# A change to a kernel

A Trainium2 kernel in raw Bass. Each change is traced through the code before it is run; then its result is given, and at the end why.

## The inputs

From the reference program:

~~~python
D_MODEL = 1024
BATCH = 1
SEQ = 1024
DEPTH = 2
CHUNK = 64
N_MIXERS = 2
POOL_WINDOWS = (2, 4, 8, 16)
N_POOL_GROUPS = len(POOL_WINDOWS)
POOL_GROUP = D_MODEL // N_POOL_GROUPS
N_HEADS = 8
HEAD_DIM = D_MODEL // N_HEADS
CONV_WIDTH = 4
D_FF = 4 * D_MODEL
RMS_EPS = 1e-6
PROJ_WIDTH = 4 * D_MODEL + 2 * N_HEADS
N_POOL_LAYERS = (DEPTH + 1) // 2
N_MLSTM_LAYERS = DEPTH // 2
kernel_name = "hybrid_pool_mlstm_sandwich_trunk"
_drawn_inputs = setup_inputs
def setup_inputs(seed: int = 0) -> dict:
    key = jax.random.key(seed)
    ks = jax.random.split(key, 20)
    nrm = jax.random.normal
    f32 = jnp.float32
    x = nrm(ks[0], (BATCH, SEQ, D_MODEL), f32)
    mix_pre_g = 1.0 + 0.02 * nrm(ks[1], (DEPTH, D_MODEL), f32)
    mix_post_g = 1.0 + 0.02 * nrm(ks[2], (DEPTH, D_MODEL), f32)
    ffn_pre_g = 1.0 + 0.02 * nrm(ks[3], (DEPTH, D_MODEL), f32)
    ffn_post_g = 1.0 + 0.02 * nrm(ks[4], (DEPTH, D_MODEL), f32)
    pool_w = nrm(ks[5], (N_POOL_LAYERS, N_POOL_GROUPS, POOL_GROUP, POOL_GROUP), f32) * POOL_GROUP ** -0.5
    pool_b = 0.02 * nrm(ks[6], (N_POOL_LAYERS, D_MODEL), f32)
    pool_scale = 1.0 + 0.1 * nrm(ks[7], (N_POOL_LAYERS, D_MODEL), f32)
    mlstm_w_in = nrm(ks[8], (N_MLSTM_LAYERS, D_MODEL, PROJ_WIDTH), f32) * D_MODEL ** -0.5
    mlstm_conv_w = nrm(ks[9], (N_MLSTM_LAYERS, CONV_WIDTH, 2 * D_MODEL), f32) * CONV_WIDTH ** -0.5
    mlstm_conv_b = 0.02 * nrm(ks[10], (N_MLSTM_LAYERS, 2 * D_MODEL), f32)
    mlstm_i_bias = 0.1 * nrm(ks[11], (N_MLSTM_LAYERS, N_HEADS), f32)
    mlstm_f_bias = (jnp.linspace(3.0, 6.0, N_HEADS, dtype=f32)[None, :]
                    + 0.1 * nrm(ks[12], (N_MLSTM_LAYERS, N_HEADS), f32))
    mlstm_head_norm_w = 1.0 + 0.02 * nrm(ks[13], (N_MLSTM_LAYERS, D_MODEL), f32)
    mlstm_w_out = nrm(ks[14], (N_MLSTM_LAYERS, D_MODEL, D_MODEL), f32) * D_MODEL ** -0.5
    mlp_w1 = nrm(ks[15], (DEPTH, D_MODEL, D_FF), f32) * D_MODEL ** -0.5
    mlp_w2 = nrm(ks[16], (DEPTH, D_FF, D_MODEL), f32) * D_FF ** -0.5
    return {"x": x, "mix_pre_g": mix_pre_g, "mix_post_g": mix_post_g,
            "ffn_pre_g": ffn_pre_g, "ffn_post_g": ffn_post_g,
            "pool_w": pool_w, "pool_b": pool_b, "pool_scale": pool_scale,
            "mlstm_w_in": mlstm_w_in, "mlstm_conv_w": mlstm_conv_w, "mlstm_conv_b": mlstm_conv_b,
            "mlstm_i_bias": mlstm_i_bias, "mlstm_f_bias": mlstm_f_bias,
            "mlstm_head_norm_w": mlstm_head_norm_w, "mlstm_w_out": mlstm_w_out,
            "mlp_w1": mlp_w1, "mlp_w2": mlp_w2}
def setup_inputs(seed=0):
    import zlib
    import numpy as np
    out = dict(_drawn_inputs(seed))
    spreads = {}
    factors = {'mix_post_g': 2.89,
     'ffn_pre_g': 9.132,
     'ffn_post_g': 8.855,
     'mlstm_conv_b': 8.0,
     'mlstm_i_bias': 64.0,
     'mlstm_head_norm_w': 26.815}
    for name, (base, spread) in spreads.items():
        noise = np.random.default_rng([zlib.crc32(name.encode()), seed]).standard_normal(out[name].shape)
        drawn = base * np.exp(spread * noise) if base else spread * noise
        out[name] = __import__('jax').numpy.asarray(drawn.astype(out[name].dtype))
    for name, factor in factors.items():
        out[name] = (out[name] * factor).astype(out[name].dtype)
    return out
~~~

## The kernel

This version passes the check below. Parts that the changes do not touch are left out, as marked.

~~~python
from contextlib import ExitStack
import numpy as np
import concourse.bass as bass
from concourse import mybir
ALU = mybir.AluOpType
ACT = mybir.ActivationFunctionType
F32 = mybir.dt.float32
F32R = mybir.dt.float32r
RADD = bass.bass_isa.ReduceOp.add
P = 128
D = 1024
SEQ = 1024
# ... lines 13 to 16 left out
HEADS = 8
HEAD_DIM = D // HEADS
TAPS = 4
LC = 128
CPH = T // LC
# ... lines 22 to 28 left out
FT = 4
# ... lines 30 to 67 left out
V_MIX_PRE, V_MIX_POST, V_FFN_PRE, V_FFN_POST = 0, 16, 32, 48
V_POOL_B, V_POOL_S = 64, 72
V_CONV_W, V_CONV_B = 80, 144
V_HEAD_NORM, V_GATE_B = 160, 168
VECS = 169
# ... lines 73 to 82 left out
def heads_out(j):
    return j // FT - 1 if j > FT and j % FT == 1 else None
# ... lines 85 to 88 left out
def plan():
# ... lines 90 to 161 left out
    project_out(STEPS // FT - 1)
# ... lines 163 to 170 left out
class OwnSteps:
    def __init__(self, engine, sem):
        self.engine, self.sem, self.n = engine, sem, 0
# ... lines 174 to 179 left out
    def finish(self, ins):
        self.end(self.begin(ins))
def build(nc, x_in, x_tokens, weights, w_first, w_second, vecs_in, consts_in, bands_in, out):
# ... lines 183 to 190 left out
    with ExitStack() as ctx:
# ... lines 192 to 201 left out
        vecs = sb("vecs", [P, VECS])
# ... lines 203 to 219 left out
        with ExitStack() as arena:
            def sb1(name, shape, dt=F32):
                return arena.enter_context(nc.sbuf_tensor(name, shape, dt))
            XQ_HI, XQ_LO = {}, {}
            for q in ("11", "21", "22", "12"):
                XQ_HI[q] = sb1(f"x{q}_hi", [P, 4, T], F32R)
                XQ_LO[q] = sb1(f"x{q}_lo", [P, 4, T], F32R)
# ... lines 227 to 239 left out
            hid_hi = sb1("hid_hi", [P, FT, T], F32R)
            hid_lo = sb1("hid_lo", [P, FT, T], F32R)
            relu_sq = sb1("relu_sq", [P, T])
            craw = sb1("craw", [P, 2, HALO + T])
            taps = sb1("taps", [P, 2 * HEADS, HALO])
            win = sb1("win", [P, 2, HALO + T])
            qT = sb1("qT", [P, 2, T])
            kT = sb1("kT", [P, T])
            vT = sb1("vT", [P, T])
            oT = sb1("oT", [P, 2, T])
            mx_b = sb1("mx_b", [P, 2, T])
            inter_b = sb1("inter_b", [P, 2, T])
            qs = sb1("qs", [P, T])
            kw = sb1("kw", [P, T])
            v_tok = sb1("v_tok", [P, CPH, HEAD_DIM + 1])
            prob = sb1("prob", [P, T])
            hnorm = sb1("hnorm", [P, T])
            state = sb1("state", [P, HEADS, HEAD_DIM + 1])
            mid = sb1("mid", [P, CPH - 1, HEAD_DIM + 1])
            rows = sb1("rows", [P, T])
            cols = sb1("cols", [P, 2, CPH, P])
# ... lines 261 to 266 stand in the diff
                w2[q] = arena.enter_context(nc.sbuf_tensor(f"w2_{q}", [P, PAIRS, T], F32))
            h_hi = arena.enter_context(nc.sbuf_tensor("h_hi", [P, H_RING, T], F32R))
            h_lo = arena.enter_context(nc.sbuf_tensor("h_lo", [P, H_RING, T], F32R))
            arena.enter_context(nc.sbuf_tensor("not_used", [P, 10 * T], F32))
            h_raw = arena.enter_context(nc.sbuf_tensor("h_raw", [P, H_RAW, T], F32))
        with ExitStack() as arena:
            end_sq = arena.enter_context(nc.sbuf_tensor("end_sq", [P, KT, T], F32))
            x_last = arena.enter_context(nc.sbuf_tensor("x_last", [P, KT, T], F32))
        def XH(half, k):
            return XQ_HI[f"{k // 4 + 1}{half + 1}"][:, k % 4, :]
        def XL(half, k):
            return XQ_LO[f"{k // 4 + 1}{half + 1}"][:, k % 4, :]
        def h_slot(n):
            if n < EARLY:
                return early_h[:, 2 * n, :], early_h[:, 2 * n + 1, :]
            return h_hi[:, n % H_RING, :], h_lo[:, n % H_RING, :]
        def pair_raw(i):
# ... lines 284 to 288 left out
        ones_row = relu_sq
        squares = [qs[:, :], vT[:, :], kT[:, :], oT[:, 0, :], oT[:, 1, :], hnorm[:, :],
# ... lines 291 to 302 left out
        bank = [psum(f"bank{i}", [P, T]) for i in range(BANKS)]
        core = [psum(f"core{i}", [P, T]) for i in range(4)]
        eight = bank + core
# ... lines 306 to 336 left out
        evac_s = {"dve": sem("evac_dve"), "act": sem("evac_act")}
        hid_ready = sem("hidden_ready")
# ... lines 339 to 408 left out
        state_ready = sem("state_ready")
        num_done = sem("numerators_done")
        ssq_ready = sem("head_ssq_ready")
# ... lines 412 to 439 left out
        def window_bank(half, k):
            if half == 0:
                return core[k % 3]
            return (core[0], core[1], core[2], bank[0], bank[1], bank[2], core[0], core[1])[k]
        def evacuated(eng, key):
            who, count = EVAC[GROUPS[key]]
            eng.wait_ge(evac_s[who], count)
# ... lines 447 to 455 left out
        def pair_banks(i):
            return core[0:3] if i % 2 else bank[0:3]
# ... lines 458 to 483 left out
        FIRST_SLOTS = {
# ... lines 485 to 487 left out
            "add": {4: (0, 1), 5: (2,), 6: (3, 4), 7: (5, 6), 8: (7,)},
# ... lines 489 to 494 left out
        def lstm_slots(b):
            return {
# ... lines 497 to 501 left out
                "add": {b + 10 + i: ks for i, ks in enumerate(SIX)},
# ... lines 503 to 509 left out
        SECOND_SLOTS = {
# ... lines 511 to 517 left out
            "add": {at + 2: (k,) for k, at in enumerate(RESIDUAL_AT)},
# ... lines 519 to 618 left out
        def _(pe):
# ... lines 620 to 622 left out
            def bank_free(g):
                if g >= BANKS:
                    who, count = EVAC[g - BANKS]
                    pe.wait_ge(evac_s[who], count)
# ... lines 627 to 629 left out
            def sum_squares(n, tiles=range(KT), o=None, order=tuple(range(KT))):
                for k in tiles:
                    at = KT * FOREGROUND.index(n) + order.index(k)
                    pe.wait_ge(sq_ready, at + 1)
                    nc.tensor.matmul((o or core[3])[:, :], ones[:, :], (end_sq[:, k, :] if n == NORMS - 1 else squares[k]),
# ... lines 635 to 649 left out
            def sum_added():
                pe.wait_ge(sq_added, KT - 1)
                nc.tensor.matmul(core[3][:, :], ones[:, :], squares[KT - 1], start=True, stop=True).then_inc(sq_summed, 1)
# ... lines 653 to 683 left out
            def second_product(n0, g0, tile0):
                split_ready(n0)
                for ks in (range(FT - 1), [FT - 1]):
                    for d in range(2):
# ... lines 688 to 690 left out
                        for k in ks:
                            if d == 0:
                                pe.wait_ge(hid_ready, tile0 + k + 1)
                            c = block_row(n0) + k * 2 * P + d * P
                            a, b = w_hi[:, c:c + P], w_lo[:, c:c + P]
                            nc.tensor.matmul(o, a, hid_hi[:, k, :], start=(k == 0), stop=False)
                            nc.tensor.matmul(o, a, hid_lo[:, k, :], start=False, stop=False)
                            last = nc.tensor.matmul(o, b, hid_hi[:, k, :], start=False, stop=(k == FT - 1))
                        if k == FT - 1:
                            last.then_inc(group_done, 1)
                for b in range(1, OUT_BLOCKS):
                    split_ready(n0 + b)
                    for d in range(2):
                        g = g0 + 2 * b + d
                        bank_free(g)
                        three_passes(g, block_row(n0 + b), lambda k: k * 2 * P + d * P,
                                     lambda k: hid_hi[:, k, :], lambda k: hid_lo[:, k, :], range(FT))
            def plain_first(layer, half):
# ... lines 709 to 711 left out
                for f in range(PLAIN):
# ... lines 713 to 719 left out
                    else:
                        who, count = EVAC[(POOL_GROUPS if layer == 0 else POOL_GROUPS + LSTM_GROUPS) + m - BANKS]
                        pe.wait_ge(evac_s[who], count)
# ... lines 723 to 818 left out
            def second(layer):
                for n in range(STEPS2):
# ... lines 821 to 832 left out
                    for d in ds:
                        if first:
                            second_free(layer, kind, d)
                        o = second_bank(d) if plain else (bank if kind in ("P1", "P6", "P7") else core)[d]
# ... lines 837 to 845 left out
            def out_piece(g, d, ks):
# ... lines 847 to 851 left out
                for k in ks:
                    if d == 0:
                        pe.wait_ge(hid_ready, FT * g + k + 1)
                    c = block_row(n) + k * 2 * P + (d % 2) * P
                    a, b = w_hi[:, c:c + P], w_lo[:, c:c + P]
                    nc.tensor.matmul(o, a, hid_hi[:, k, :], start=(k == 0), stop=False)
                    nc.tensor.matmul(o, a, hid_lo[:, k, :], start=False, stop=False)
                    last = nc.tensor.matmul(o, b, hid_hi[:, k, :], start=False, stop=(k == FT - 1))
                if ks[-1] == FT - 1:
                    last.then_inc(group_done, 1)
            def last_head(j, g):
# ... lines 863 to 875 left out
                for d in range(4, KT):
                    out_piece(g, d, range(FT))
# ... lines 878 to 882 left out
            def turn_gates(half):
# ... lines 884 to 886 left out
                for c in range(CPH):
                    last = nc.tensor.transpose(core[3][:, c * P:(c + 1) * P], rows[:, c * LC:(c + 1) * LC], ident)
                last.then_inc(gate_cols, 1)
            def turn(j):
                pe.wait_ge(qk_ready, 2 * (j + 1))
                evacuated(pe, ("head", j, 2))
                if j:
                    pe.wait_ge(gated_ready, j)
                    pe.wait_ge(state_ready, j)
                    pe.wait_ge(hnorm_ready, j)
                for c in range(CPH):
                    s = slice(c * LC, (c + 1) * LC)
                    nc.tensor.transpose(core[0][:, s], kT[:, s], ident)
                for c in range(CPH):
                    s = slice(c * LC, (c + 1) * LC)
                    nc.tensor.transpose(core[1][:, s], vT[:, s], ident)
                for c in range(CPH):
                    s = slice(c * LC, (c + 1) * LC)
                    last = nc.tensor.matmul(core[2][:, s], kT[:, s], qT[:, j % 2, s], start=True, stop=True)
                last.then_inc(turned, 1)
            W = HEAD_DIM + 1
            def updates(j):
                pe.wait_ge(kw_ready, j + 1)
                pe.wait_ge(vtok_ready, j + 1)
                for c in range(CPH):
                    o = core[c // 2][:, (c % 2) * W:(c % 2 + 1) * W]
                    last = nc.tensor.matmul(o, kw[:, c * LC:(c + 1) * LC], v_tok[:, c, :], start=True, stop=True)
                last.then_inc(update_done, 1)
            def numerators(j):
# ... lines 916 to 918 left out
                for c in range(CPH):
                    s = slice(c * LC, (c + 1) * LC)
                    o = core[2 + c // 2][:, (c % 2) * W:(c % 2 + 1) * W]
# ... lines 922 to 927 left out
            def turn_back(j):
                pe.wait_ge(hnorm_ready, j + 1)
                pe.wait_ge(state_ready, j + 1)
                for c in range(CPH):
                    s = slice(c * LC, (c + 1) * LC)
                    last = nc.tensor.transpose(core[0][:, s], hnorm[:, s], ident)
                last.then_inc(hT_done, 1)
            def lstm():
                pe.wait_ge(vecs_in_s, 32)
                for j in range(STEPS):
                    half = j // HEADS
                    g = heads_out(j)
                    if g is not None:
                        second_product(BLOCK["out", g, 0], GROUPS["out", g, 0], FT * g)
# ... lines 942 to 956 left out
                last_head(STEPS - 1, STEPS // FT - 1)
            pe.wait_ge(consts_set, 3)
            keep_clock(core[3], 9)
# ... lines 960 to 997 left out
        def normed(eng, out, src, gain):
            return eng.scalar_tensor_tensor(out=out, in0=src, scalar=vecs[:, gain:gain + 1], in1=rstd[:, :],
                                            op0=ALU.mult, op1=ALU.mult)
# ... lines 1001 to 1014 left out
        def add_residual(eng, steps, low):
            (_, half), post, _, _ = CHAINS[0]
            eng.wait_ge(rstd_ready, NORM_POST[0] + 1)
            for k in range(KT):
                scaled = steps.begin(normed(eng, step_t[:, :], y[half][:, k, :], post + k))
                low(k)
                steps.end(scaled)
                if k == 0:
                    eng.wait_ge(x_first_landed, 16)
                eng.tensor_tensor(y[half][:, k, :], x_first[:, k, :], step_t[:, :], ALU.add).then_inc(xnew_ready, 1)
# ... lines 1025 to 1052 left out
        def _(act):
            steps = OwnSteps(act, act_own)
# ... lines 1055 to 1063 left out
            def root(n):
                src = tot
                if n in FOREGROUND:
                    act.wait_ge(sq_summed, SUMMED[n])
                    src = core[3] if n < NORMS - 1 else bank[0]
# ... lines 1069 to 1072 left out
                nc.scalar.activation(tot[:, :], src[:, :], ACT.Sqrt, bias=eps[:, :], scale=1.0 / D).then_inc(std_ready, 1)
# ... lines 1074 to 1119 left out
            def plain_out(layer, s):
# ... lines 1121 to 1137 left out
                steps.finish(nc.scalar.activation(h, h, ACT.Square))
# ... lines 1139 to 1168 left out
            def pairs_first(layer):
# ... lines 1170 to 1175 left out
                def squared(i, row):
                    h = y[i % 2][:, row, :]
                    steps.finish(nc.scalar.activation(h, h, ACT.Relu))
                    nc.scalar.activation(h, h, ACT.Square).then_inc(h_squared, 1)
                for c in range(total):
# ... lines 1181 to 1194 left out
                    if name == "P4":
                        steps.finish(nc.scalar.activation(y[i % 2][:, H_ROW["P2"], :], x[:, :], ACT.Relu))
# ... lines 1197 to 1256 left out
            def gates(half):
                t = [y[half][0:HEADS, i, :] for i in range(8)]
                act.wait_ge(gate_z, half + 1)
                steps.finish(nc.scalar.activation(t[2], t[1], ACT.Abs))
                steps.finish(nc.scalar.activation(t[3], t[2], ACT.Exp, scale=-1.0))
                nc.scalar.activation(t[4], t[3], ACT.Ln, bias=1.0).then_inc(gate_l, 1)
            def gate_weights(half):
# ... lines 1264 to 1269 left out
                nc.scalar.activation(rows[96:96 + HEADS, :], t[7], ACT.Exp, scale=-1.0).then_inc(gate_exp, 1)
                act.wait_ge(gate_exp, half + 1)
                act.dma_start(row_scratch[half, 0], t[3]).then_inc(rows_stored, 16)
                act.dma_start(row_scratch[half, 1], rows[64:64 + HEADS, :]).then_inc(rows_stored, 16)
            def tick(j, part):
                at = HEAD_BLOCKS * j + part
                chain_slot(3 if j < HEADS else 4, LSTM_SLOTS[3 if j < HEADS else 4], at)
            def out_copy(g, k):
                n = GROUPS["out", g, k]
                act.wait_ge(group_done, COUNT[n])
                nc.scalar.copy(y[g // 2][:, k, :], bank[n % BANKS][:, :]).then_inc(evac_s["act"], 1)
            def value_copy(j):
                act.wait_ge(group_done, COUNT[GROUPS["head", j, 2]])
                if j:
                    act.wait_ge(turned, j)
                nc.scalar.copy(vT[:, :], bank[GROUPS["head", j, 2] % BANKS][:, :]).then_inc(evac_s["act"], 1)
            def output_gate(j):
                act.wait_ge(group_done, COUNT[GROUPS["head", j, 3]])
# ... lines 1288 to 1294 stand in the diff
                    act.wait_ge(qs_ready, j - 1)
                    act.wait_ge(turned, j - 1)
                nc.scalar.activation(qT[:, j % 2, :], win[:, 0, HALO:], ACT.Silu).then_inc(qk_ready, 1)
            def keys(j):
                act.wait_ge(conv_ready, 2 * j + 2)
                nc.scalar.activation(kT[:, :], win[:, 1, HALO:], ACT.Silu).then_inc(qk_ready, 1)
            def first_head():
                split_hi(BLOCK["gate", 0] + 1)
                split_hi(BLOCK["head", 0, 0] + 1)
                gates(0)
                split_hi(BLOCK["head", 0, 1] + 1)
                conv_input(0, 0)
                conv_input(0, 1)
                split_hi(BLOCK["head", 0, 2] + 1)
                value_copy(0)
                split_hi(BLOCK["head", 0, 3] + 1)
                gate_weights(0)
# ... lines 1312 to 1315 left out
            def lstm():
                first_head()
                for j in range(1, STEPS + 1):
# ... lines 1319 to 1326 left out
                    if j == STEPS:
# ... lines 1328 to 1330 left out
                        split_hi(BLOCK["out", STEPS // FT - 1, 1])
                        steps.finish(nc.scalar.activation(ssq[:, 1, 0:1], eps[:, :], ACT.Sqrt))
                        head_norm(j - 1)
                        continue
                    if j % HEADS == 0:
                        split_hi(BLOCK["gate", half] + 1)
                    split_hi(BLOCK["head", j, 0] + 1)
                    if j % HEADS == 0:
                        gates(half)
                    if j % HEADS == 1:
                        act.wait_ge(rows_stored, 32 * (half + 1))
                        rows_to_all(j - 1)
                    tick(j - 1, 3)
                    split_hi(BLOCK["head", j, 1] + 1)
                    conv_input(j, 0)
                    by_tokens(j - 1)
                    decay_matrix(j - 1)
                    tick(j, 0)
                    query(j)
                    if j % HEADS:
                        rows_to_all(j)
                    tick(j, 1)
# ... lines 1353 to 1362 stand in the diff
                        gate_weights(half)
                g = STEPS // FT - 1
                for b in range(1, OUT_BLOCKS):
                    split_hi(BLOCK["out", g, b] + 1)
                for k in range(KT - 2):
                    post_square(5, k)
                split_hi(BLOCK["first", 1, 0, 1])
                for k in range(KT - 2, KT):
                    post_square(5, k)
            def conv_input(j, t):
                act.wait_ge(group_done, COUNT[GROUPS["head", j, t]])
                o = bank[GROUPS["head", j, t] % BANKS]
                tile, i = t * HEADS + j % HEADS, TAPS - 1
                if j:
                    act.wait_ge(conv_ready, 2 * j - 1 + t)
                    act.wait_ge(qk_ready, 2 * j - 1 + t)
                nc.scalar.activation(win[:, t, HALO:], o[:, :], ACT.Identity,
                                     bias=vecs[:, V_CONV_B + tile:V_CONV_B + tile + 1],
                                     scale=vecs[:, V_CONV_W + i * 2 * HEADS + tile:V_CONV_W + i * 2 * HEADS + tile + 1])
                nc.scalar.copy(craw[:, t, HALO:], o[:, :]).then_inc(evac_s["act"], 1)
            def rows_to_all(j):
                if j >= 2:
                    act.wait_ge(prob_ready, j - 1)
                    act.wait_ge(state_ready, j - 1)
# ... lines 1387 to 1400 left out
            def by_tokens(j):
# ... lines 1402 to 1406 left out
                for c in range(CPH):
                    s = slice(c * LC, (c + 1) * LC)
                    last = nc.scalar.activation(kw[:, s], core[0][:, s], ACT.Copy,
                                                scale=cols[:, h, c, 32 + head:33 + head])
                last.then_inc(kw_ready, 1)
                nc.scalar.copy(v_tok[:, :, 0:HEAD_DIM],
                               core[1][:, :].rearrange("p (c d) -> p c d", c=CPH)).then_inc(vtok_ready, 1)
            def head_squares(j):
                act.wait_ge(num_done, j + 1)
                if j:
                    act.wait_ge(hT_done, j)
                for c in range(CPH):
                    o = (c % 2) * (HEAD_DIM + 1)
                    last = nc.scalar.activation(hnorm[:, c * LC:(c + 1) * LC],
                                                core[2 + c // 2][:, o:o + HEAD_DIM], ACT.Square,
                                                accum_out=small[:, 0, c:c + 1])
                last.then_inc(ssq_ready, 1)
            def head_root(j):
                act.wait_ge(den_ready, j + 1)
                nc.scalar.activation(small[:, 6, :], small[:, 5, :], ACT.Sqrt, bias=eps[:, :],
                                     scale=1.0 / HEAD_DIM).then_inc(hstd_ready, 1)
            def head_norm(j):
                head_squares(j)
                head_root(j)
# ... lines 1431 to 1439 left out
            def token_square(half, c):
                i = half * CPH + c
                act.wait_ge(x_tok_s[i], 16)
                steps.finish(nc.scalar.activation(token_sq, x_tok(half, c), ACT.Square, accum_out=ssq[:, 0, i:i + 1]))
            def token_root(half):
                s = slice(half * CPH, (half + 1) * CPH)
                nc.scalar.activation(ssq[:, 1, s], ssq[:, 0, s], ACT.Sqrt, bias=eps[:, :],
                                     scale=1.0 / D).then_inc(tok_std, 1)
            def pooled_high(half, k):
                at = KT * half + k
                act.wait_ge(windows_done, at + 1)
                nc.scalar.activation(XH(half, k), window_bank(half, k)[:, :], ACT.Copy,
                                     scale=vecs[:, V_MIX_PRE + k:V_MIX_PRE + k + 1]).then_inc(pooled_hi, 1)
            def pool_out(half, k):
                g = GROUPS["pool", half, k]
                act.wait_ge(group_done, COUNT[g])
                nc.scalar.activation(y[half][:, k, :], bank[g % BANKS][:, :], ACT.Identity,
                                     bias=pool_bs[:, k:k + 1],
                                     scale=vecs[:, V_POOL_S + k:V_POOL_S + k + 1]).then_inc(evac_s["act"], 1)
            norms = [0, 1, 13]
            act.dma_start(vecs[:, :], vecs_in).then_inc(vecs_in_s, 16)
            act.dma_start(consts[:, :], consts_in).then_inc(vecs_in_s, 16)
            act.wait_ge(consts_set, 1)
            steps.finish(nc.scalar.activation(ssq[:, 1, 0:1], eps[:, :], ACT.Sqrt))
# ... lines 1464 to 1475 left out
            for k in range(KT):
                pool_out(0, k)
                act.wait_ge(evac_s["act"], EVAC[GROUPS["pool", 0, k]][1])
# ... lines 1479 to 1512 left out
        def _(dve):
            steps = OwnSteps(dve, dve_own)
            norms = [0, 1, 13]
            def split_lo(n):
# ... lines 1517 to 1521 left out
                dve.tensor_tensor(w_lo[:, s], raw[:, (n % RAW) * BLK:(n % RAW + 1) * BLK],
                                  w_hi[:, s].bitcast(F32), ALU.subtract).then_inc(lo_ready, 1)
# ... lines 1524 to 1526 left out
            def token_bands(half):
# ... lines 1528 to 1530 left out
                steps.finish(dve.reciprocal(rs[:, s], ssq[:, 1, s]))
                if half:
                    dve.wait_ge(windows_done, KT)
                for c in range(CPH):
                    i = half * CPH + c
                    r = rs[:, i:i + 1]
                    ins = dve.tensor_scalar(band[c], band_consts[:, 0:B_FIRST], r, None, ALU.mult)
                    if i == 0:
                        steps.finish(ins)
                        ins = dve.tensor_scalar(
                            band[c].rearrange("p (w n) -> p w n", w=NW)[:, :, 0:HALO],
                            band_consts[:, B_FIRST:BANDS].rearrange("p (w n) -> p w n", w=NW),
                            r, None, ALU.mult)
                    if i == CPH - 1:
                        dve.tensor_scalar(halo_band.rearrange("p (w n) -> p w n", w=NW),
                                          band_consts[:, 0:B_FIRST].rearrange("p (w n) -> p w n", w=NW)[:, :, P:SPAN],
                                          r, None, ALU.mult).then_inc(halo_ready, 1)
                    ins.then_inc(bands_ready, 1)
            def pooled_low(half, k):
                at = KT * half + k
                dve.wait_ge(pooled_hi, at + 1)
                dve.scalar_tensor_tensor(out=XL(half, k), in0=window_bank(half, k)[:, :],
                                         scalar=vecs[:, V_MIX_PRE + k:V_MIX_PRE + k + 1],
                                         in1=XH(half, k).bitcast(F32),
                                         op0=ALU.mult, op1=ALU.subtract).then_inc(pooled_ready, 1)
            def take_out(half, n0, g0, first):
                for b in range(OUT_BLOCKS):
                    if b or n0 != BLOCK["out", STEPS // FT - 1, 0]:
                        split_lo(n0 + b + 1)
                    for d in range(2):
# ... lines 1561 to 1565 left out
                        dve.wait_ge(evac_s["act"], EVAC[GROUPS["out", 2 * half, k]][1])
                        dve.tensor_tensor(y[half][:, k, :], bank[g % BANKS][:, :], y[half][:, k, :],
                                          ALU.add).then_inc(evac_s["dve"], 1)
            def chain_total(k, m):
# ... lines 1570 to 1574 left out
                dve.tensor_tensor(acc[:, :], sq[:, 0, :] if k == 1 else acc[:, :], sq[:, k % 2, :],
                                  ALU.add).then_inc(chain_sum, 1)
# ... lines 1577 to 1579 left out
            def chain_residual(chain, k):
                (_, half), post, _, _ = CHAINS[chain]
                at = KT * chain + k
                steps.finish(normed(dve, step_t[:, :], y[half][:, k, :], post + k))
                dve.wait_ge(xold_landed[at % 2], 16 * ((at - KT) // 2 + 1))
                dve.tensor_tensor(y[half][:, k, :], xold[:, at % 2, :], step_t[:, :], ALU.add).then_inc(xnew_ready, 1)
# ... lines 1586 to 1591 left out
            def chain_low(chain, k):
# ... lines 1593 to 1596 left out
                dve.tensor_tensor(XL(half, k), y[half][:, k, :], XH(half, k).bitcast(F32),
                                  ALU.subtract).then_inc(chain_lo, 1)
# ... lines 1599 to 1601 left out
            def chain_slot(chain, slots, at):
# ... lines 1603 to 1609 left out
                if pre is not None:
                    for k in slots["add"].get(at, ()):
# ... lines 1612 to 1624 left out
            def pair_sums(layer, i, which):
# ... lines 1626 to 1630 left out
                if which == 0:
                    if n:
                        dve.wait_ge(lo_ready, PAIR[n // PAIRS if i else layer - 1, (i - 1) % PAIRS, "P3"][0] + 1)
                    dve.tensor_tensor(s[S1], a[A21], a[A22], ALU.add).then_inc(sums_ready, 1)
                    dve.wait_ge(sums_ready, 4 * n + 1)
                    dve.tensor_tensor(s[S2], s[S1], a[A11], ALU.subtract).then_inc(sums_ready, 1)
                else:
                    dve.tensor_tensor(s[S3], a[A11], a[A21], ALU.subtract).then_inc(sums_ready, 1)
                    dve.wait_ge(sums_ready, 4 * n + 2)
                    dve.tensor_tensor(s[S4], a[A12], s[S2], ALU.subtract).then_inc(sums_ready, 1)
            def pair_lo(layer, c):
# ... lines 1642 to 1649 left out
                dve.tensor_tensor(w_lo[:, s], of, w_hi[:, s].bitcast(F32), ALU.subtract).then_inc(lo_ready, 1)
            def input_sum(layer, which):
                if which == 0:
                    dve.wait_ge(hn_ready, CHAIN["pool" if layer == 0 else "lstm", 1] + 1)
                    ins = dve.tensor_tensor(quad(0, 0), quad(1, 0), quad(0, 0), ALU.subtract)
                elif which == 1:
                    ins = dve.tensor_tensor(quad(1, 0), quad(1, 1), quad(1, 0), ALU.subtract)
                elif which == 2:
                    ins = dve.tensor_tensor(quad(1, 1), quad(1, 1), quad(0, 0), ALU.subtract)
                else:
                    ins = dve.tensor_tensor(quad(0, 1), quad(0, 1), quad(1, 1), ALU.subtract)
                ins.then_inc(t_sum, 1)
                dve.wait_ge(t_sum, 4 * layer + which + 1)
            def input_low(layer, which):
# ... lines 1664 to 1666 left out
                dve.tensor_tensor(whole(XQ_LO[name]), src, whole(XQ_HI[name]).bitcast(F32),
                                  ALU.subtract).then_inc(t_ready, 1)
            def plain_low(layer, f):
                dve.wait_ge(hp_hi_ready, layer * PLAIN + f + 1)
                dve.tensor_tensor(hp_lo[:, f, :], h_plain[:, f % 2, :], hp_hi[:, f, :].bitcast(F32),
                                  ALU.subtract).then_inc(hp_ready, 1)
# ... lines 1673 to 1693 left out
            def hidden_sums(layer, i):
# ... lines 1695 to 1697 left out
                dve.tensor_tensor(h[:, H_ROW["P5"], :], h[:, H12, :], h[:, H_ROW["P1"], :], ALU.subtract).then_inc(h_sums, 1)
                dve.tensor_tensor(h[:, H_ROW["P7"], :], h[:, H_ROW["P3"], :], h[:, H12, :], ALU.subtract).then_inc(h_sums, 1)
                dve.wait_ge(h_sums, 4 * n + 1)
                dve.tensor_tensor(h[:, H_ROW["P6"], :], h[:, H_ROW["P3"], :], h[:, H_ROW["P5"], :], ALU.subtract).then_inc(h_sums, 1)
                dve.wait_ge(h_sums, 4 * n + 3)
                dve.tensor_tensor(h[:, H_ROW["P4"], :], h[:, H_ROW["P2"], :], h[:, H_ROW["P6"], :], ALU.subtract).then_inc(h_sums, 1)
            def pairs_first(layer):
# ... lines 1705 to 1708 left out
                for c in range(total):
# ... lines 1710 to 1715 left out
                    if name == "P2":
                        dve.wait_ge(p1_copied, n + 1)
                        r = h[:, H_ROW["P1"], :]
                        dve.tensor_tensor(r, z[:, :], r, ALU.add).then_inc(c11_added, 1)
                    if name == "P7":
                        dve.wait_ge(p5_copied, n + 1)
                        r = h[:, H_ROW["P3"], :]
                        dve.tensor_tensor(r, x[:, :], r, ALU.add).then_inc(c22_added, 1)
                    if name == "P3":
                        dve.wait_ge(u2_copied, n + 1)
                        r = h[:, H12, :]
                        dve.tensor_tensor(r, yb[:, :], r, ALU.add).then_inc(c12_added, 1)
# ... lines 1728 to 1740 left out
            def hidden_lo(layer, n):
# ... lines 1742 to 1744 left out
                dve.tensor_tensor(lo, h_raw[:, at % H_RAW, :], hi.bitcast(F32), ALU.subtract).then_inc(h_lo_ready, 1)
            def second_sum(layer, n):
# ... lines 1747 to 1752 left out
                if kind == "P4":
                    dve.wait_ge(w2_landed[A21][i // W2_PER], 16 * (layer + 1))
                    dve.wait_ge(w2_landed[A22][i // W2_PER], 16 * (layer + 1))
                    ins = dve.tensor_tensor(a21, a21, a22, ALU.add)
                elif kind == "P6":
# ... lines 1758 to 1760 left out
                    ins = dve.tensor_tensor(a11, a21, a11, ALU.subtract)
                elif kind == "P7":
                    dve.wait_ge(w2_sums, sum_count(layer, "P6", i))
                    dve.wait_ge(lo_ready, STEP[layer, SECOND_ORDER.index("P4") * PAIRS + i][0] + 1)
                    ins = dve.tensor_tensor(a22, a22, a11, ALU.subtract)
                else:
                    dve.wait_ge(lo_ready, STEP[layer, PAIRS + i][0] + 1)
                    ins = dve.tensor_tensor(a12, a12, a11, ALU.subtract)
                ins.then_inc(w2_sums, 1)
            def second_lo(layer, n):
# ... lines 1771 to 1779 left out
                dve.tensor_tensor(w_lo[:, s], second_weight(n), w_hi[:, s].bitcast(F32), ALU.subtract).then_inc(lo_ready, 1)
            def second_add(layer, n):
# ... lines 1782 to 1784 left out
                if kind == "N1":
                    for at, d in enumerate(LAST_D):
                        bank_complete(dve, layer, kind, at, KT)
                        dve.tensor_tensor(y[1][:, d, :], second_bank(d)[:, :], y[1][:, d, :], ALU.add).then_inc(y_added, 1)
                    return
                if kind == "P7":
                    dve.wait_ge(y_added, ADDS * layer + ADD_END["P4"])
                    for d in range(4, KT):
                        dve.wait_ge(y_copied, COPIES * layer + d + 1)
                        dve.tensor_tensor(y[0][:, d, :], y[1][:, d, :], y[0][:, d, :], ALU.add).then_inc(y_added, 1)
# ... lines 1795 to 1802 left out
                o = core if kind in ("P2", "P4", "P5", "P3") else bank
                for d in range(4):
                    bank_complete(dve, layer, kind, d, 4)
                    dve.tensor_tensor(y[half][:, r + d, :], o[d][:, :], y[half][:, r + d, :], ALU.add).then_inc(y_added, 1)
# ... lines 1807 to 1819 left out
            def gates(half):
# ... lines 1821 to 1826 left out
                dve.tensor_scalar(t[1], o[fr:fr + HEADS, :], vecs[fr:fr + HEADS, bi:bi + 1], None,
                                  ALU.add).then_inc(gate_z, 1)
                steps.finish(dve.tensor_scalar(t[0], o[0:HEADS, :], vecs[0:HEADS, bi:bi + 1], None, ALU.add))
                dve.wait_ge(gate_z, half + 1)
                dve.sem_inc(evac_s["dve"], 1)
            def gate_chain(half, between):
                t = [y[half][0:HEADS, i, :] for i in range(8)]
                dve.wait_ge(gate_l, half + 1)
                steps.finish(dve.scalar_tensor_tensor(out=t[4], in0=t[1], scalar=0.0, in1=t[4],
                                                      op0=ALU.min, op1=ALU.subtract))
                for c in range(CPH):
                    s = slice(c * LC, (c + 1) * LC)
                    ins = dve.tensor_tensor_scan(t[2][:, s], zrow[:, :], t[4][:, s], 0.0, ALU.add, ALU.add)
                steps.finish(ins)
                steps.finish(dve.tensor_tensor(t[0], t[0], t[2], ALU.subtract))
                between()
                for c in range(CPH):
# ... lines 1844 to 1846 left out
                    steps.finish(dve.tensor_tensor_scan(t[3][:, s], zrow[:, :], t[0][:, s], m_run[:, i:i + 1],
                                                        ALU.add, ALU.max))
                    steps.finish(dve.tensor_tensor(m_run[:, i + 1:i + 2], t[3][:, e - 1:e], t[2][:, e - 1:e], ALU.add))
                    dve.tensor_scalar(t[5][:, s], t[3][:, s], -1.0, m_run[:, i:i + 1], ALU.mult, ALU.add)
                    ins = dve.tensor_scalar(t[6][:, s], t[0][:, s], t[3][:, e - 1:e], None, ALU.subtract)
                steps.finish(ins)
                dve.tensor_tensor(t[7], t[2], t[3], ALU.add).then_inc(gate_args, 1)
            def gate_tail(half):
# ... lines 1855 to 1857 left out
                steps.finish(dve.tensor_scalar(rows[32:32 + HEADS, :], t[6], KSCALE, None, ALU.mult))
                dve.sem_inc(gate_rows, 1)
            def gate_columns(half):
                dve.wait_ge(gate_cols, half + 1)
                dve.tensor_copy(cols[:, half, :, :].rearrange("p c r -> p (c r)"), core[3][:, :]).then_inc(gate_cols_ready, 1)
            def conv(j, t):
                tile = t * HEADS + j % HEADS
                src = craw[:, t, :]
                dve.wait_ge(evac_s["act"], EVAC[GROUPS["head", j, t]][1])
                steps.finish(dve.tensor_copy(src[:, 0:HALO], taps[:, tile, :]))
                dve.tensor_copy(taps[:, tile, :], src[:, T:T + HALO])
                dst = win[:, t, HALO:]
                for i in range(TAPS - 1):
                    lag = TAPS - 1 - i
                    w = vecs[:, V_CONV_W + i * 2 * HEADS + tile:V_CONV_W + i * 2 * HEADS + tile + 1]
                    ins = dve.scalar_tensor_tensor(out=dst, in0=src[:, HALO - lag:HALO + T - lag], scalar=w, in1=dst,
                                                   op0=ALU.mult, op1=ALU.add)
                    if i < TAPS - 2:
                        steps.finish(ins)
                ins.then_inc(conv_ready, 1)
            def probabilities(j):
# ... lines 1879 to 1881 left out
                    dve.wait_ge(num_done, j)
                dve.scalar_tensor_tensor(out=prob[:, :], in0=core[2][:, :], scalar=KSCALE, in1=mx_b[:, j % 2, :],
                                         op0=ALU.mult, op1=ALU.mult).then_inc(prob_ready, 1)
            def states(j):
                dve.wait_ge(update_done, j + 1)
                if j:
                    dve.wait_ge(num_done, j)
                for c in range(CPH - 1):
                    state_after(j, c).then_inc(mid_ready, 1)
                    dve.wait_ge(mid_ready, (CPH - 1) * j + c + 1)
            def state_after(j, c):
                o = core[c // 2][:, (c % 2) * (HEAD_DIM + 1):(c % 2 + 1) * (HEAD_DIM + 1)]
                e = (c + 1) * LC
                before = state[:, j % HEADS, :] if c == 0 else mid[:, c - 1, :]
                after = mid[:, c, :] if c < CPH - 1 else state[:, j % HEADS, :]
                return dve.scalar_tensor_tensor(out=after, in0=before, scalar=inter_b[:, j % 2, e - 1:e], in1=o,
                                                op0=ALU.mult, op1=ALU.add)
# ... lines 1899 to 1906 stand in the diff
                steps.finish(ins)
                steps.finish(dve.scalar_tensor_tensor(out=small[:, 2, :], in0=small[:, 1, :], scalar=-1.0,
# ... lines 1909 to 1916 stand in the diff
                steps.finish(dve.tensor_tensor(small[:, 7, :], small[:, 7, :], small[:, 4, :], ALU.mult))
                for c in range(CPH):
                    o = (c % 2) * (HEAD_DIM + 1)
                    ins = dve.tensor_scalar(hnorm[:, c * LC:(c + 1) * LC], core[2 + c // 2][:, o:o + HEAD_DIM],
                                            small[:, 7, c:c + 1], None, ALU.mult)
                ins.then_inc(hnorm_ready, 1)
            def gate_head(j):
# ... lines 1924 to 1936 stand in the diff
                dve.wait_ge(qk_ready, 2 * j + 1)
                if j:
                    dve.wait_ge(num_done, j)
                dve.tensor_tensor(qs[:, :], qT[:, j % 2, :], inter_b[:, j % 2, :], ALU.mult).then_inc(qs_ready, 1)
            def tick(j, part):
                at = HEAD_BLOCKS * j + part
                chain_slot(3 if j < HEADS else 4, LSTM_SLOTS[3 if j < HEADS else 4], at)
            def first_head():
                split_lo(BLOCK["gate", 0] + 1)
                gates(0)
                split_lo(BLOCK["head", 0, 0] + 1)
                split_lo(BLOCK["head", 0, 1] + 1)
                gate_chain(0, lambda: split_lo(BLOCK["head", 0, 2] + 1))
                split_lo(BLOCK["head", 0, 3] + 1)
                conv(0, 0)
                conv(0, 1)
                gate_tail(0)
                tick(0, 2)
            def lstm():
                dve.wait_ge(group_done, STEP[0, STEPS2 - 1][1])
                dve.memset(taps[:, :, :], 0.0)
# ... lines 1958 to 1963 stand in the diff
                for j in range(1, STEPS + 1):
                    half = j // HEADS
                    g = heads_out(j)
                    if g is not None:
                        take_out(g // 2, BLOCK["out", g, 0], GROUPS["out", g, 0], g % 2 == 0)
                    if j == STEPS:
                        tick(j - 1, 3)
                        probabilities(j - 1)
                        split_lo(BLOCK["out", STEPS // FT - 1, 1])
                        states(j - 1)
                        denominators(j - 1)
                        normalize(j - 1)
                        gate_head(j - 1)
                        continue
                    if j % HEADS == 0:
                        split_lo(BLOCK["gate", half] + 1)
                        gates(half)
                    split_lo(BLOCK["head", j, 0] + 1)
                    tick(j - 1, 3)
                    split_lo(BLOCK["head", j, 1] + 1)
                    conv(j, 0)
                    if j % HEADS == 1:
                        gate_columns(half)
                        rows_for(j - 1)
                    probabilities(j - 1)
                    tick(j, 0)
                    if j % HEADS == 0:
                        gate_chain(half, lambda: None)
                    states(j - 1)
                    tick(j, 1)
# ... lines 1994 to 2001 stand in the diff
                    gate_head(j - 1)
                    if j % HEADS == 0:
                        gate_tail(half)
                g = STEPS // FT - 1
                take_out(g // 2, BLOCK["out", g, 0], GROUPS["out", g, 0], g % 2 == 0)
                for k in range(KT - 3):
                    chain_total(k, CHAIN_SUMS[5])
                split_lo(BLOCK["first", 1, 0, 1])
                for k in range(KT - 3, KT):
                    chain_total(k, CHAIN_SUMS[5])
            dve.wait_ge(vecs_in_s, 32)
            dve.tensor_tensor(pool_bs[:, :], vecs[:, V_POOL_B:V_POOL_B + KT], vecs[:, V_POOL_S:V_POOL_S + KT],
                              ALU.mult).then_inc(bs_ready, 1)
            token_bands(0)
            for b in range(POOL_BLOCKS):
                split_lo(b)
            for k in range(KT):
                pooled_low(0, k)
            token_bands(1)
            for k in range(1, KT):
# ... lines 2022 to 2024 left out
                dve.tensor_tensor(squares[k], squares[k - 1], squares[k], ALU.add).then_inc(sq_added, 1)
# ... lines 2026 to 2030 left out
            add_residual(dve, steps, low)
# ... lines 2032 to 2035 left out
            for k in range(KT + 1):
                if k < KT:
                    normed(dve, y[0][:, k, :], y[0][:, k, :], V_FFN_PRE + k).then_inc(hn0_part, 1)
                if k:
                    dve.wait_ge(hn0_hi, k)
                    dve.wait_ge(hn0_part, k)
                    dve.tensor_tensor(XL(0, k - 1), y[0][:, k - 1, :],
                                      XH(0, k - 1).bitcast(F32), ALU.subtract).then_inc(hn0_tiles, 1)
# ... lines 2044 to 2053 left out
            dve.tensor_tensor(end_sq[:, 1, :], end_sq[:, 0, :], end_sq[:, 1, :], ALU.add).then_inc(end_sums, 1)
            dve.wait_ge(sq_ready, base + 8)
            dve.tensor_tensor(end_sq[:, 3, :], end_sq[:, 2, :], end_sq[:, 3, :], ALU.add).then_inc(end_sums, 1)
            dve.wait_ge(end_sums, 2)
            dve.tensor_tensor(end_sq[:, 3, :], end_sq[:, 1, :], end_sq[:, 3, :], ALU.add).then_inc(end_sums, 1)
# ... lines 2059 to 2062 left out
def kernel(x, mix_pre_g, mix_post_g, ffn_pre_g, ffn_post_g, pool_w, pool_b, pool_scale,
# ... lines 2064 to 2072 left out
    def first_pairs(w1):
        tiles = tiles_of(w1[:, PLAIN * P:], KT, P).reshape(PAIRS, 2, P, 2, FT * P)
        return tiles.transpose(0, 2, 1, 3, 4).reshape(PAIRS, P, 4 * FT * P)
# ... lines 2076 to 2086 left out
    outs = [tiles_of(w_out[0][g * FT * P:(g + 1) * FT * P], FT, 2 * P) for g in range(2)]
# ... lines 2088 to 2120 left out
~~~

## The check

Each version is built for the chip and then run in the instruction-level simulator with its race detector on. The run must end, and the outputs must be finite and agree with the reference within bounds. A version can fail by a data race, a semaphore race, a deadlock, NaN or inf, wrong values, a read of memory that it has not written, or a refusal by the build. The simulator fills memory that was never written with NaN and refuses most reads of bytes that still belong to an earlier tile.

## Change 1, to the kernel above

~~~diff
--- before.py
+++ after.py
@@ -261,6 +261,7 @@
             small = sb1("small", [P, 8, CPH])
             zrow = sb1("zrow", [HEADS, LC])
             m_run = sb1("m_run", [HEADS, STEPS])
+            half_norm = sb1("half_norm", [P, HEADS])
         with ExitStack() as arena:
             w2 = {}
             for q in (A11, A21, A22, A12):
@@ -1288,7 +1289,7 @@
                 if j >= 2:
                     act.wait_ge(gated_ready, j - 1)
                 nc.scalar.activation(oT[:, j % 2, :], bank[GROUPS["head", j, 3] % BANKS][:, :],
-                                     ACT.Sigmoid).then_inc(evac_s["act"], 1)
+                                     ACT.Tanh, scale=0.5).then_inc(evac_s["act"], 1)
             def query(j):
                 act.wait_ge(conv_ready, 2 * j + 1)
                 if j >= 2:
@@ -1353,10 +1354,9 @@
                     split_hi(BLOCK["head", j, 2] + 1)
                     conv_input(j, 1)
                     value_copy(j)
-                    head_squares(j - 1)
+                    head_norm(j - 1)
                     split_hi(BLOCK["head", j, 3] + 1)
                     keys(j)
-                    head_root(j - 1)
                     tick(j, 2)
                     output_gate(j)
                     if j % HEADS == 0:
@@ -1899,8 +1899,6 @@
             def denominators(j):
                 h, head = j // HEADS, j % HEADS
                 dve.wait_ge(num_done, j + 1)
-                state_after(j, CPH - 1).then_inc(state_ready, 1)
-                dve.wait_ge(ssq_ready, j + 1)
                 for b in range(2):
                     den = core[2 + b][:, 0:2 * (HEAD_DIM + 1)].rearrange("p (c w) -> p c w", c=2)[:, :, HEAD_DIM:HEAD_DIM + 1]
                     ins = dve.tensor_copy(small[:, 1, 2 * b:2 * b + 2].rearrange("p (c o) -> p c o", o=1), den)
@@ -1909,8 +1907,10 @@
                                                       in1=small[:, 1, :], op0=ALU.mult, op1=ALU.max))
                 steps.finish(dve.tensor_tensor(small[:, 3, :], small[:, 2, :], cols[:, h, :, 96 + head], ALU.max))
                 steps.finish(dve.reciprocal(small[:, 4, :], small[:, 3, :]))
+                dve.wait_ge(ssq_ready, j + 1)
                 steps.finish(dve.tensor_tensor(small[:, 1, :], small[:, 0, :], small[:, 4, :], ALU.mult))
                 dve.tensor_tensor(small[:, 5, :], small[:, 1, :], small[:, 4, :], ALU.mult).then_inc(den_ready, 1)
+                state_after(j, CPH - 1).then_inc(state_ready, 1)
             def normalize(j):
                 dve.wait_ge(hstd_ready, j + 1)
                 steps.finish(dve.reciprocal(small[:, 7, :], small[:, 6, :]))
@@ -1924,13 +1924,14 @@
                 k = j % HEADS
                 dve.wait_ge(hT_done, j + 1)
                 dve.wait_ge(evac_s["act"], EVAC[GROUPS["head", j, 3]][1])
-                steps.finish(dve.scalar_tensor_tensor(out=relu_sq[:, :], in0=core[0][:, :],
-                                                      scalar=vecs[:, V_HEAD_NORM + k:V_HEAD_NORM + k + 1],
-                                                      in1=oT[:, j % 2, :], op0=ALU.mult, op1=ALU.mult))
+                w = half_norm[:, k:k + 1]
+                steps.finish(dve.scalar_tensor_tensor(out=relu_sq[:, :], in0=oT[:, j % 2, :], scalar=1.0,
+                                                      in1=core[0][:, :], op0=ALU.add, op1=ALU.mult))
                 dve.sem_inc(gated_ready, 1)
-                steps.finish(dve.tensor_copy(hid_hi[:, j % FT, :], relu_sq[:, :]))
-                dve.tensor_tensor(hid_lo[:, j % FT, :], relu_sq[:, :], hid_hi[:, j % FT, :].bitcast(F32),
-                                  ALU.subtract).then_inc(hid_ready, 1)
+                steps.finish(dve.tensor_scalar(hid_hi[:, j % FT, :], relu_sq[:, :], w, None, ALU.mult))
+                dve.scalar_tensor_tensor(out=hid_lo[:, j % FT, :], in0=relu_sq[:, :], scalar=w,
+                                         in1=hid_hi[:, j % FT, :].bitcast(F32),
+                                         op0=ALU.mult, op1=ALU.subtract).then_inc(hid_ready, 1)
             def rows_for(j):
                 dve.wait_ge(bcast_landed[j % 2], 32 * (j // 2 + 1))
                 dve.tensor_tensor(mx_b[:, j % 2, :], mask, mx_b[:, j % 2, :], ALU.subtract).then_inc(mm_ready, 1)
@@ -1958,6 +1959,7 @@
                 dve.memset(zrow[:, :], 0.0)
                 dve.memset(m_run[:, 0:1], 0.0)
                 dve.memset(rows[:, :], 0.0)
+                dve.tensor_scalar(half_norm[:, :], vecs[:, V_HEAD_NORM:V_HEAD_NORM + HEADS], 0.5, None, ALU.mult)
                 dve.memset(state[:, :, :], 0.0)
                 steps.finish(dve.memset(v_tok[:, :, HEAD_DIM:], 1.0))
                 first_head()
@@ -1994,8 +1996,8 @@
                     split_lo(BLOCK["head", j, 2] + 1)
                     conv(j, 1)
                     denominators(j - 1)
+                    normalize(j - 1)
                     split_lo(BLOCK["head", j, 3] + 1)
-                    normalize(j - 1)
                     if j % HEADS:
                         rows_for(j)
                     tick(j, 2)
~~~

### Trace

1. The hunks, in diff order.
 - `half_norm = sb1("half_norm", [P, HEADS])`: new SBUF buffer, 32 bytes per partition, placed last in the first arena.
 - `output_gate`: Sigmoid becomes `ACT.Tanh, scale=0.5`, into `oT[:, j % 2, :]`.
 - ACT `lstm`: `head_norm(j - 1)` replaces `head_squares(j - 1)`, and the later `head_root(j - 1)` goes.
 - `denominators`: `state_after(...).then_inc(state_ready, 1)` moves to the end, and `dve.wait_ge(ssq_ready, j + 1)` moves past the two copies out of `core[2]` and `core[3]`.
 - `gate_head`: new arithmetic with `half_norm`, on `relu_sq`, `hid_hi`, `hid_lo`.
 - DVE `lstm` start: one `tensor_scalar` writes `half_norm`.
 - DVE loop: `normalize(j - 1)` moves before `split_lo(BLOCK["head", j, 3] + 1)`.

2. Does `half_norm` fit and stay intact? Growth is 32 bytes, after `m_run`, so no printed offset in its arena moves. Later arenas reuse this space. The write follows `dve.wait_ge(group_done, STEP[0, STEPS2 - 1][1])`, the same gate as the memsets beside it. Its last read is in `gate_head(15)`, shortly after the last use of nearby `small` in `normalize(15)`. Layer 1's loads into the other arenas are left out; no printed line overwrites it sooner.

3. Is `half_norm` written before `gate_head` reads it? The write has no increment of its own. Behind it on VectorE come `memset(state)` and `steps.finish(dve.memset(v_tok[:, :, HEAD_DIM:], 1.0))`. The Trainium skill's PSUM page gives VectorE a strict FIFO queue. The neighbouring `taps`, `zrow`, `m_run` and `rows` writes share that fence, and many finished operations precede `gate_head(0)` in the first loop trip. Its source `vecs` was waited for by `dve.wait_ge(vecs_in_s, 32)`. This closes.

4. Is the gate arithmetic right? The old value was `core[0] * g * sigmoid(z)`. With t = tanh(z/2), sigmoid(z) = 0.5 (1 + t). The new `relu_sq` is `(oT + 1) * core[0]`, and the scalar is `0.5 * g`. The high part is the rounded product, and the low part is `relu_sq * w - hid_hi`. The values agree apart from rounding.

5. Are the operands of `gate_head` legal, and are its releases in place? The first instruction has SBUF `oT` and PSUM `core[0]`: one PSUM tensor input. `w` is a `[P, 1]` scalar. `hid_hi` and `hid_lo` are still written as F32R, with the `.bitcast(F32)` read used elsewhere. `gated_ready` follows the finished instruction that reads `oT` and `core[0]`, which are the bytes `output_gate` and `turn` may next overwrite. `relu_sq` is read later only on VectorE before the next overwrite, and `steps.finish` waits of `denominators` and `normalize` lie between those reads and that overwrite.

6. Does joining `head_squares` and `head_root` deadlock? Take j = 1. ACT runs `conv_input(1, 1)`, `value_copy(1)`, then `head_norm(0)`. It needs `num_done >= 1`, then `den_ready >= 1`. VectorE runs `split_lo` of the next block, `conv(1, 1)`, then `denominators(0)`. Its convolution needs the ACT copy already issued, and its `ssq_ready >= 1` comes from `head_squares(0)`. VectorE then waits on `hstd_ready >= 1`, given by `head_root(0)`. ACT's removed work between the two halves was `split_hi` and `keys(j)`; neither feeds `den_ready`. Both old orders already met `num_done` before the fourth weight split, so no new PE prerequisite arises there. Trip j = 8 follows the same order, with `gate_weights(1)` still after the norm. At j = 16 ACT already called `head_norm(15)`. No cycle shows.

7. Is the later `state_ready` harmful? `state_after(j, 3)` reads `core[1]`, `mid[:, 2, :]` and `inter_b[:, j % 2, ...]`. PE's `turn(j + 1)` waits for `state_ready >= j + 1` before overwriting `core[1]`. `turn_back(j)` waits for `j + 1`, and VectorE issues the increment before `normalize(j)`, so nothing waits backwards. `rows_to_all(j)` waits for `state_ready >= j - 1`, which covers head j - 2, the previous user of that `inter_b` slot. `num_done` still precedes the overwrite of `state`. This holds for j = 0, 8 and 15.

8. What did the moved `ssq_ready` wait order? Before, VectorE passed `dve.wait_ge(ssq_ready, j + 1)` and only then read `core[2 + b]`. Now it reads them directly after `dve.wait_ge(num_done, j + 1)`. For the data of `small[:, 0, :]` the new place suffices: its first reader is `small[:, 0, :] * small[:, 4, :]`, after the wait. `small[:, 1, :]` is a disjoint row from ACT's `accum_out`.

9. Is anything else on those banks? ACT's `head_squares(j)` waits on the same `num_done >= j + 1` (and `hT_done >= j`), then reads `core[2 + c // 2][:, o:o + HEAD_DIM]`: c = 0, 1 in `core[2]`, c = 2, 3 in `core[3]`. VectorE copies columns 128 and 257 of the same two banks on all 128 partitions. For j = 0 both engines are released by the same increment to 1, and no semaphore lies between ACT's squares and the copies. The same holds for j = 7 and j = 15. `[P, T]` F32 with T = 512 is 2 KiB, one full bank, so banks and quadrants coincide.

10. Can two reads be harmless? As plain data, reads do not conflict. The Trainium skill's PSUM page however states that ScalarE and VectorE on one bank and quadrant at once collide, reads against reads included, with disjoint columns no protection, and that colliding readers mostly get wrong data. Could different arrival times order them? Nothing enforces any: ACT arrives after `value_copy(j + 1)`, VectorE after `conv(j + 1, 1)`, and at j = 15 VectorE arrives straight after `states(15)`. The `ssq_ready` increment used to separate them.

11. Does any other pair now share a bank? `normalize` reads `core[2]` and `core[3]` after `hstd_ready`, so after all squares. `state_after` reads `core[1]`, which ACT's squares never touch. Only the denominator copies are exposed.

12. Weighing: the arithmetic, the space, the waits for `state_ready` and the merged norm hold on the printed lines. The one fault is the unordered access of ACT and VectorE to `core[2]` and `core[3]`, present for all 16 heads. The doubt is whether the detector reports two reads of one bank. The forecast is a PSUM bank conflict at the denominator copies.

Verdict before the run: it fails with a data race (chance of passing: 42 in 100).

### Result

The version failed with a data race.

~~~text
PsumBankConflict: PSUM bank conflict (core 0): DVE READ(core2) and the earlier Activation READ(core2) both use PSUM bank 6, partitions 0-31, and nothing orders them: the earlier instruction is Activation instruction #666 and engine DVE is only synchronized with Activation instructions through #663.
Prior Instruction I-13506 : ACT Activation out=[dt.float32@hnorm_set+128:[[512, 128], [1, 128]], dt.float32@small_set+1:[[32, 128], [1, 1]]] in=[dt.float32@core2_set+129:[[512, 128], [1, 128]], 0, 1, 0] func=ActivationFunctionType.Square 
Current Instruction I-17865 : DVE TensorCopy wait:S[numerators_done]>=1 out=[dt.float32@small_set+4:[[32, 128], [1, 2]]] in=[dt.float32@core2_set+128:[[512, 128], [129, 2]]] 
~~~

## Trying a fix

Steps 8 to 10 name it: Activation #666, the `core2+129` Square for c = 1, against VectorE's `core2+128` copy, released by `numerators_done` >= 1 alone, in bank 6. Both `den` copies need `ssq_ready` first; `state_after` can stay late, since it reads only `core[1]`.

~~~diff
--- before.py
+++ after.py
@@ -1900,4 +1900,5 @@
                 h, head = j // HEADS, j % HEADS
                 dve.wait_ge(num_done, j + 1)
+                dve.wait_ge(ssq_ready, j + 1)
                 for b in range(2):
                     den = core[2 + b][:, 0:2 * (HEAD_DIM + 1)].rearrange("p (c w) -> p c w", c=2)[:, :, HEAD_DIM:HEAD_DIM + 1]
@@ -1908,5 +1909,4 @@
                 steps.finish(dve.tensor_tensor(small[:, 3, :], small[:, 2, :], cols[:, h, :, 96 + head], ALU.max))
                 steps.finish(dve.reciprocal(small[:, 4, :], small[:, 3, :]))
-                dve.wait_ge(ssq_ready, j + 1)
                 steps.finish(dve.tensor_tensor(small[:, 1, :], small[:, 0, :], small[:, 4, :], ALU.mult))
                 dve.tensor_tensor(small[:, 5, :], small[:, 1, :], small[:, 4, :], ALU.mult).then_inc(den_ready, 1)
~~~

`ssq_ready` is raised by the last of the four squares, so both copies now follow every ACT read of `core[2]` and `core[3]`. ACT raises it before waiting for `den_ready`, so no cycle arises, and no count or space total changes. The remaining risk is a fault hidden behind head 0, most likely in left-out lines: the reuse of the bytes of `half_norm`, or an order that rested on the earlier `state_ready`. Both look unlikely. Chance of passing: 85 in 100.

The patched version passed the check.

The pass confirms that this wait keeps the copies behind the squares; the patched version was not run on a chip. The patch cures the fault and gives up only the overlap that the moved wait allowed: the copies, and the three instructions after them up to the reciprocal of `small[:, 3, :]`, can no longer run beside the squares. "reads only `core[1]`" is true of PSUM alone: `state_after` also reads `mid` and `inter_b`. The forecast's doubts about left-out lines were guesses; no hunk was tested alone.

## Why change 1 failed

The deciding rule is in the message and the Trainium skill's PSUM page: two engines may not use one bank and quadrant at once, reads included, even at disjoint columns. Before the change, the `ssq_ready` wait ahead of the copies kept the two engines apart.

A chip is exposed too: the skill reports PSUM_COLLISION and mostly wrong data for overlapping ScalarE and VectorE reads. This kernel on a chip was not run.

The trace in hindsight. The forecast before the run was right. Steps 8 to 10 decided it, and their column numbers recount correctly: 128, and 129 + 128 = 257.

Step 5's "`relu_sq` is read later only on VectorE" goes further than the printed lines: `ones_row = relu_sq` is printed, and its uses are left out.

The result settles step 12's doubt whether two reads of one bank are reported. The patched version keeps the merged `head_norm`, the tanh gate, `half_norm` and the late `state_ready`, so the conclusions of steps 2 to 7 agree with its pass in the simulator, though none of these hunks was run alone.

To carry over. When a semaphore wait is moved down to the first reader of the data it announces, check what else it ordered. If two of TensorE, ScalarE and VectorE access the same PSUM bank and quadrant, that wait may be all that keeps them apart, and it is needed even where both only read and the columns are disjoint.
